# A change to a kernel

A Trainium2 kernel in Tile. Each change is traced through the code before it is run; then its result is given, and at the end why.

## The inputs

From the reference program:

~~~python
D_MODEL = 1024
BATCH = 1
SEQ = 1024
DEPTH = 1
MEM_LEN = 256
MIX_W = 512
N_BRANCH = 3
CONV_K = 3
SB_HEADS = 8
SB_HEAD_DIM = MIX_W // SB_HEADS
SB_BLOCK = 128
RWKV_HEADS = 8
RWKV_HEAD = MIX_W // RWKV_HEADS
DECAY_LORA = 64
ICLR_LORA = 64
GATE_LORA = 128
VRES_LORA = 32
DECAY_SCALE = math.exp(-0.5)
CA_HEADS = 4
CA_HEAD_DIM = D_MODEL // CA_HEADS
FFN_DIM = 2816
FFN_CONV_K = 3
RMS_EPS = 1e-6
GN_EPS = 64e-5
CONV_COLS = 3 * MIX_W
SB_COLS = 3 * MIX_W
GATE_COLS = N_BRANCH * D_MODEL
RWKV_COLS = 3 * MIX_W + DECAY_LORA + ICLR_LORA + GATE_LORA
COMB_COLS = CONV_COLS + SB_COLS + GATE_COLS + RWKV_COLS
OFF_SB = CONV_COLS
OFF_GATE = OFF_SB + SB_COLS
OFF_RWKV = OFF_GATE + GATE_COLS
kernel_name = "hybrid_gated_conv_stickbreak_rwkv7_block"
_drawn_inputs = setup_inputs
def setup_inputs(seed: int = 0) -> dict:
    key = jax.random.key(seed)
    ks = iter(jax.random.split(key, 48))
    def nrm(shape, scale):
        return jax.random.normal(next(ks), shape, jnp.float32) * scale
    def gain(shape):
        return 1.0 + nrm(shape, 0.02)
    L, Lv, D, W, F = DEPTH, DEPTH - 1, D_MODEL, MIX_W, FFN_DIM
    return {
        "x": nrm((BATCH, SEQ, D), 1.0),
        "mem": nrm((BATCH, MEM_LEN, D), 1.0),
        "norm_mix": gain((L, D)),
        "w_comb": nrm((L, D, COMB_COLS), D ** -0.5),
        "conv_w": nrm((L, CONV_K, W), 0.5),
        "mu_rwkv": jax.random.uniform(next(ks), (L, RWKV_COLS), jnp.float32),
        "w0": 0.5 + nrm((L, W), 0.5),
        "w_lora": nrm((L, DECAY_LORA, W), 0.1),
        "a0": nrm((L, W), 0.3),
        "a_lora": nrm((L, ICLR_LORA, W), 0.1),
        "g_lora": nrm((L, GATE_LORA, W), GATE_LORA ** -0.5),
        "k_k": 1.0 + nrm((L, W), 0.1),
        "k_a": 1.0 + nrm((L, W), 0.1),
        "r_k": nrm((L, RWKV_HEADS, RWKV_HEAD), 0.1),
        "lnx_w": gain((L, W)),
        "lnx_b": nrm((L, W), 0.02),
        "w_vres": nrm((Lv, D, VRES_LORA), D ** -0.5),
        "mu_vres": jax.random.uniform(next(ks), (Lv, VRES_LORA), jnp.float32),
        "v0": nrm((Lv, W), 0.3),
        "v_lora": nrm((Lv, VRES_LORA, W), 0.1),
        "branch_proj": nrm((L, N_BRANCH, W, D), W ** -0.5),
        "gate_b": nrm((L, N_BRANCH, D), 0.01),
        "w_mix_out": nrm((L, D, D), D ** -0.5),
        "norm_ca": gain((L, D)),
        "norm_mem": gain((L, D)),
        "ca_wq": nrm((L, D, D), D ** -0.5),
        "ca_wkv": nrm((L, D, 2 * D), D ** -0.5),
        "ca_wo": nrm((L, D, D), D ** -0.5),
        "norm_ffn": gain((L, D)),
        "ffn_up": nrm((L, D, 2 * F), D ** -0.5),
        "ffn_conv_w": nrm((L, FFN_CONV_K, 2 * F), 0.5),
        "ffn_conv_b": nrm((L, 2 * F), 0.02),
        "ffn_down": nrm((L, F, D), F ** -0.5),
        "norm_final": gain((D,)),
    }
def setup_inputs(seed=0):
    import zlib
    import numpy as np
    out = dict(_drawn_inputs(seed))
    spreads = {}
    factors = {'norm_mix': 2.794,
     'k_k': 8.0,
     'lnx_w': 8.0,
     'lnx_b': 8.0,
     'gate_b': 8.0,
     'norm_ca': 8.0,
     'norm_mem': 8.0,
     'norm_ffn': 5.396,
     'ffn_conv_b': 5.024,
     'norm_final': 2.842}
    for name, (base, spread) in spreads.items():
        noise = np.random.default_rng([zlib.crc32(name.encode()), seed]).standard_normal(out[name].shape)
        drawn = base * np.exp(spread * noise) if base else spread * noise
        out[name] = jnp.asarray(drawn.astype(out[name].dtype))
    for name, factor in factors.items():
        out[name] = (out[name] * factor).astype(out[name].dtype)
    return out
~~~

## The kernel

This version passes the check below. Parts that the changes do not touch are left out, as marked.

~~~python
import math
from contextlib import ExitStack
import concourse.bass as bass
import concourse.tile as tile
from concourse import mybir
from concourse.masks import make_identity
F32 = mybir.dt.float32
F32R = mybir.dt.float32r
AF = mybir.ActivationFunctionType
ALU = mybir.AluOpType
PSUM = bass.MemoryType.PSUM
DRAM = bass.MemoryType.DRAM
P = 128
D = 1024
T = 1024
KD = D // P
W = 512
MEM = 256
FF = 2816
NF = FF // P
NT = T // P
DS = math.exp(-0.5)
RMS_EPS = 1e-6
GN_EPS = 64e-5
OFF_SB = 3 * W
OFF_GATE = 6 * W
OFF_RWKV = OFF_GATE + 3 * D
SEG = 256
NSEG = T // SEG
CH = 64
CPS = SEG // CH
RIGHT = "right"
FILL_R = 22
FILL_S = 2
def hybrid_block(tc, A, out, dbg=None, stop=None):
    nc = tc.nc
    v_, s_, g_, pe = nc.vector, nc.scalar, nc.gpsimd, nc.tensor
    dma = nc.sync.dma_start
    root = ExitStack()
    def pool(stack, name, bufs=1, space=None):
        kw = dict(name=name, bufs=bufs)
        if space is not None:
            kw["space"] = space
        if space is not DRAM:
            kw["reuse_waits"] = "tile"
        return stack.enter_context(tc.tile_pool(**kw))
    def f32(ap):
        return ap.bitcast(F32)
    with root:
        const = pool(root, "const")
        pd = pool(root, "pd", 2, PSUM)
        pq = pool(root, "pq", 4, PSUM)
        dram = pool(root, "dram", 1, DRAM)
        def PD():
            return pd.tile([P, 1024], F32, name="pd")
        def PQ():
            return pq.tile([P, 512], F32, name="pq")
        gate_d = dram.tile([3, KD, P, T], F32, name="gate_d")
        y_d = dram.tile([3, P, 4, T], F32, name="y_d")
        AR_d = dram.tile([NSEG, P, 4, CPS, 2, CH], F32, name="AR_d")
        BK_d = dram.tile([NSEG, P, 4, CPS, 2, CH], F32, name="BK_d")
        v_d = dram.tile([P, 4, T], F32, name="v_d")
        bon_d = dram.tile([P, 4, T], F32, name="bon_d")
        g_d = dram.tile([P, 4, T], F32, name="g_d")
        ident = const.tile([P, P], F32, name="ident")
        make_identity(nc, ident)
        blk2 = const.tile([P, 2], F32, name="blk2")
        v_.memset(blk2, 0.0)
        v_.memset(blk2[0:64, 0:1], 1.0)
        v_.memset(blk2[64:128, 1:2], 1.0)
        bm = const.tile([P, P], F32, name="bm")
# ... lines 72 to 74 left out
        cmat = const.tile([P, P], F32, name="cmat")
        v_.scalar_tensor_tensor(cmat, bm, -1.0 / 64, ident, ALU.mult, ALU.add)
        gm = const.tile([P, P], F32, name="gm")
        g_.memset(gm, 1.0)
# ... lines 79 to 85 left out
        PC = const.tile([P, 4, 16], F32, name="PC")
        prm = const.tile([P, 78], F32, name="prm")
        prf = const.tile([P, 176], F32, name="prf")
        omm = const.tile([P, 14], F32, name="omm")
# ... lines 90 to 92 left out
        OF = {n: o for n, o, _ in prm_src}
        def flat(ap):
            n = len(ap.shape)
            names = " ".join("abcd"[:n])
            return ap.rearrange(f"{names} -> ({names})") if n > 1 else ap
        def params():
            with tc.tile_pool(name="prow", bufs=1, reuse_waits="tile") as pr:
                rows = pr.tile([78, P], F32, name="rows")
                for n, o, r in prm_src:
                    dma(rows[o:o + r, :], flat(A[n]).rearrange("(r p) -> r p", p=P))
                ps = PQ()
                pe.transpose(out=ps[:, 0:78], in_=rows, identity=ident[0:78, 0:78])
                s_.copy(prm, ps[:, 0:78])
                v_.tensor_scalar(omm, prm[:, 0:14], -1.0, 1.0, ALU.mult, ALU.add)
                cw = A["ffn_conv_w"][0]
                for half in range(2):
                    rf = pr.tile([88, P], F32, name=f"rf{half}")
                    if half == 0:
                        dma(rf, cw[0:2].rearrange("k (r p) -> (k r) p", p=P))
                    else:
                        dma(rf[0:44, :], cw[2].rearrange("(r p) -> r p", p=P))
                        dma(rf[44:88, :], A["ffn_conv_b"][0].rearrange("(r p) -> r p", p=P))
                    ps = PQ()
                    pe.transpose(out=ps[:, 0:88], in_=rf, identity=ident[0:88, 0:88])
                    s_.copy(prf[:, half * 88:half * 88 + 88], ps[:, 0:88])
        def col(name, j):
            return prm[:, OF[name] + j:OF[name] + j + 1]
        def bcast_row(pl, ap, name):
            t = pl.tile([P, D], F32, name=name)
            dma(t, ap.to_broadcast([P, D]))
            return t
        def rsqrt(pl, v, n):
            r = pl.tile([P, n], F32, name="rs", bufs=4)
            t = pl.tile([P, n], F32, name="rt", bufs=4)
            s_.activation(t, v, AF.Sqrt)
            v_.reciprocal(r, t)
            v_.tensor_tensor(t, r, r, ALU.mult)
            v_.tensor_tensor(t, t, v, ALU.mult)
            v_.tensor_scalar(t, t, -0.5, 1.5, ALU.mult, ALU.add)
            v_.tensor_tensor(r, r, t, ALU.mult)
            return r
        def rms_scale(pl, xt, gb, o):
            junk = pl.tile([P, D], F32, name="junk")
            ss = pl.tile([P, 1], F32, name="ss", bufs=4)
            s_.activation(junk, xt, AF.Square, accum_out=ss)
            xg = pl.tile([P, D], F32, name="xg", bufs=2)
            g_.tensor_tensor(xg, xt, gb, ALU.mult)
            v_.tensor_scalar(ss, ss, 1.0 / D, RMS_EPS, ALU.mult, ALU.add)
            rs = rsqrt(pl, ss, 1)
            v_.tensor_scalar(o, xg, rs, None, ALU.mult)
        def norm_T(pl, xt, gb, hi, lo, c0):
            xs = pl.tile([P, D], F32, name="xs", bufs=2)
            rms_scale(pl, xt, gb, xs)
            for b in range(2):
                ps = PQ()
                for j in range(4):
                    pe.transpose(out=ps[:, j * P:(j + 1) * P],
                                 in_=xs[:, (4 * b + j) * P:(4 * b + j + 1) * P], identity=ident)
                p3 = ps.rearrange("p (j t) -> p j t", j=4)
                h = hi[:, 4 * b:4 * b + 4, c0:c0 + P]
                s_.copy(h, p3)
                v_.tensor_tensor(lo[:, 4 * b:4 * b + 4, c0:c0 + P], p3, f32(h), ALU.subtract)
        def split_tile(pl, src, shape, lo_e="dve", tag="w", parts=2, rbufs=3):
            lo = pl.tile(shape, F32R, name=tag + "l")
            hi = pl.tile(shape, F32R, name=tag + "h")
            n = shape[1] // parts
            for q in range(parts):
                sl = slice(q * n, (q + 1) * n)
                raw = pl.tile([P, n] + list(shape[2:]), F32, name=tag + "r", bufs=rbufs)
                with tc.high_priority(offset=400):
                    dma(raw, src[:, sl])
                with tc.high_priority(offset=100):
                    s_.copy(hi[:, sl], raw)
                    (v_ if lo_e == "dve" else g_).tensor_tensor(lo[:, sl], raw, f32(hi[:, sl]),
                                                                ALU.subtract)
            return hi, lo
        def dense_fm(ps, wh, wl, xh, xl, nk, kw, half_outer=False):
            def three(k, h):
                o = ps[:, h * 512:(h + 1) * 512]
                pe.matmul(o, wh(k), xh(k, h), start=k == 0, stop=False)
                pe.matmul(o, wh(k), xl(k, h), start=False, stop=False)
                pe.matmul(o, wl(k), xh(k, h), start=False, stop=k == nk - 1)
# ... lines 175 to 189 left out
        xn_hi = xnp.tile([P, KD, T], F32R, name="xn_hi")
        xn_lo = xnp.tile([P, KD, T], F32R, name="xn_lo")
        w_comb = A["w_comb"][0].rearrange("(k p) c -> p k c", p=P)
        def proj(pl, c0, half_outer=False, **kw):
            wh, wl = split_tile(pl, w_comb[:, :, c0:c0 + P], [P, KD, P], **kw)
            ps = PD()
            dense_fm(ps, lambda k: wh[:, k, :], lambda k: wl[:, k, :],
                     lambda k, h: xn_hi[:, k, h * 512:(h + 1) * 512],
                     lambda k, h: xn_lo[:, k, h * 512:(h + 1) * 512], KD, None, half_outer)
            return ps
        wf = pool(mix, "wf", 2)
        params()
        with tc.tile_pool(name="start", bufs=1, reuse_waits="tile") as sp:
            gb = bcast_row(sp, A["norm_mix"][0:1, :], "gb")
            for i in range(NT):
                xt = sp.tile([P, D], F32, name="xt", bufs=8)
                dma(xt, A["x"][0, i * P:(i + 1) * P, :])
                norm_T(sp, xt, gb, xn_hi, xn_lo, i * P)
        def head_stats(src, st, c, tts):
            for tt in tts:
                pe.matmul(st[:, c(tt):c(tt) + 2], src(tt), blk2, start=True, stop=True)
        def bcast_T(pl, vals, tag):
            bc = pl.tile([P, 16, 64], F32, name=tag)
            s_.copy(bc, vals[:, 0:16][:, :, None].to_broadcast([P, 16, 64]))
            return bc
        with ExitStack() as st:
            wp = wf
            kp = pool(st, "kp", 1)
            lw = kp.tile([P, W], F32, name="lw")
            dma(lw[0:64, :], A["w_lora"][0])
            dma(lw[64:128, :], A["a_lora"][0])
            gw = kp.tile([P, W], F32, name="gw")
            dma(gw, A["g_lora"][0])
            rm = kp.tile([P, T], F32, name="rm")
            v_.memset(rm, 1.0)
            v_.memset(rm[:, ::CH], 0.0)
            def shifted(c, idx, tag, bufs=1, half_outer=False):
                ps = proj(wp, OFF_RWKV + c * P, half_outer)
                t = kp.tile([P, T], F32, name=tag, bufs=bufs)
                s_.activation(t, ps, AF.Identity, scale=omm[:, idx:idx + 1])
                v_.scalar_tensor_tensor(t[:, 1:T], ps[:, 0:T - 1], prm[:, idx:idx + 1],
                                        t[:, 1:T], ALU.mult, ALU.add)
                return t
# ... lines 233 to 236 left out
            def lora(w, x):
                ps = PD()
                for h in range(2):
                    pe.matmul(ps[:, h * 512:(h + 1) * 512], w, x[:, h * 512:(h + 1) * 512],
                              start=True, stop=True)
                return ps
            for p in range(4):
                cs_ = slice(p * P, (p + 1) * P)
                sg = kp.tile([P, T], F32, name="sg")
                s_.activation(sg, lora(lw[0:64, cs_], xl[0:64, :]), AF.Sigmoid,
                              bias=col("w0", p))
                a = kp.tile([P, T], F32, name="a", bufs=2)
                s_.activation(a, lora(lw[64:128, cs_], xl[64:128, :]), AF.Sigmoid,
                              bias=col("a0", p))
                gt = kp.tile([P, T], F32, name="gt")
                s_.copy(gt, lora(gw[:, cs_], xg))
                dma(g_d[:, p, :], gt)
                cs = kp.tile([P, T], F32, name="cs")
# ... lines 255 to 257 left out
                Pt = kp.tile([P, T], F32, name="Pt")
# ... lines 259 to 261 left out
                AR = kp.tile([P, 16, 2, CH], F32, name="AR")
                BK = kp.tile([P, 16, 2, CH], F32, name="BK")
                def c3(t):
                    return t.rearrange("p (c t) -> p c t", t=CH)
                k = shifted(4 + p, 4 + p, "k")
                kkr = kp.tile([P, T], F32, name="kkr")
                s_.activation(kkr, k, AF.Identity, scale=col("k_k", p))
                sq = kp.tile([P, T], F32, name="sq", bufs=2)
# ... lines 270 to 272 left out
                nv = kp.tile([P, 16], F32, name="nv", bufs=2)
                v_.tensor_copy(nv, stt[:, 0:16])
                nr = kp.tile([P, 16], F32, name="nr", bufs=2)
                s_.activation(nr, nv, AF.Sqrt)
                v_.tensor_scalar(nr, nr, 1e-30, None, ALU.max)
                ni = kp.tile([P, 16], F32, name="ni", bufs=2)
# ... lines 279 to 305 left out
                rk = kp.tile([P, T], F32, name="sq", bufs=2)
# ... lines 307 to 312 left out
                bon = kp.tile([P, T], F32, name="bon")
# ... lines 314 to 323 left out
        ftp = pool(mix, "ft", 2)
        def conv_tile(j):
            ps = proj(wf, W + j * P, lo_e="pool")
            u = ftp.tile([P, T], F32, name="ft")
            s_.copy(u, ps)
            ps = proj(wf, 2 * W + j * P, lo_e="pool")
            v_.tensor_tensor(u, ps, u, ALU.mult)
            t = ftp.tile([P, T], F32, name="ft")
            s_.activation(t, u, AF.Identity, scale=col("conv_w", 8 + j))
            v_.scalar_tensor_tensor(t[:, 1:T], u[:, 0:T - 1], col("conv_w", 4 + j), t[:, 1:T],
                                    ALU.mult, ALU.add)
            v_.scalar_tensor_tensor(t[:, 2:T], u[:, 0:T - 2], col("conv_w", j), t[:, 2:T],
                                    ALU.mult, ALU.add)
            ps = proj(wf, j * P, lo_e="pool")
            v_.tensor_tensor(t, ps, t, ALU.mult)
            dma(y_d[0][:, j, :], t)
        def gate_tile(n, j):
            ps = proj(wf, OFF_GATE + n * D + j * P, lo_e="pool")
            t = ftp.tile([P, T], F32, name="ft")
            s_.activation(t, ps, AF.Sigmoid, bias=col("gate_b", n * KD + j))
            dma(gate_d[n, j], t)
        fillers = [(lambda n=n, j=j: gate_tile(n, j)) for n in range(3) for j in range(KD)]
        fillers = fillers[:18] + [(lambda j=j: conv_tile(j)) for j in range(4)] + fillers[18:]
        def fill(n):
            for _ in range(min(n, len(fillers))):
                fillers.pop(0)()
        with ExitStack() as st:
            rp = pool(st, "rp", 1)
            S = rp.tile([P, 4, P], F32, name="S", bufs=2)
            v_.memset(S, 0.0)
            for s in range(NSEG):
                t0 = s * SEG
                AR = rp.tile([P, 4, CPS, 2, CH], F32, name="ARs")
                dma(AR.rearrange("p a c x t -> p (a c x t)"),
                    AR_d[s].rearrange("p a c x t -> p (a c x t)"))
                BK = rp.tile([P, 4, CPS, 2, CH], F32, name="BKs")
                dma(BK.rearrange("p a c x t -> p (a c x t)"),
                    BK_d[s].rearrange("p a c x t -> p (a c x t)"))
                v3 = rp.tile([P, 4, SEG + CH], F32, name="v3")
# ... lines 363 to 367 left out
                G = rp.tile([P, CPS, 8, P], F32, name="G")
# ... lines 369 to 380 left out
                n_d = dram.tile([2, 32, 32, 32], F32, name=f"n_d{s}")
                y3_d = dram.tile([3, 32, 32, 32], F32, name=f"y3_d{s}")
# ... lines 383 to 386 left out
                N = rp.tile([64, 32, 32], F32, name="slv", bufs=3)
                dma(N.rearrange("s i t -> s (i t)"), n_d.rearrange("b s i t -> (b s) (i t)"))
                Y = rp.tile([64, 32, 32], F32, name="slv", bufs=3)
                g_.memset(Y, 0.0)
                g_.memset(Y.rearrange("s i t -> s (i t)")[:, ::33], 1.0)
                for j in range(31, 0, -1):
                    n = 32 - j
                    tm = rp.tile([64, 256], F32, name="tm", bufs=2)
# ... lines 395 to 398 left out
                YT = rp.tile([32, 32, 32], F32, name="slv", bufs=3)
# ... lines 400 to 402 left out
                Y11T = rp.tile([32, 32, 32], F32, name="slv", bufs=3)
                dma(Y11T, y3_d[2].rearrange("s i t -> i s t"))
                Y22 = rp.tile([32, 32, 32], F32, name="slv", bufs=3)
# ... lines 406 to 410 left out
                Am = rp.tile([32, 32, 32], F32, name="slv", bufs=3)
# ... lines 412 to 427 left out
                ys = rp.tile([P, 4, SEG], F32, name="ys")
                for c in range(CPS):
                    BKT = rp.tile([P, 4, P], F32, name="BKT", bufs=2)
# ... lines 431 to 435 left out
                    UV = rp.tile([P, 8, 64], F32, name="UV", bufs=2)
# ... lines 437 to 441 left out
                    PCm = rp.tile([P, 4, P], F32, name="PCm")
# ... lines 443 to 452 left out
                    X = rp.tile([64, 8, 64], F32, name="X", bufs=2)
# ... lines 454 to 464 left out
                    S2 = rp.tile([P, 4, P], F32, name="S", bufs=2)
# ... lines 466 to 477 left out
                    S = S2
                cen = rp.tile([P, 4, SEG], F32, name="cen")
                sq = rp.tile([P, 4, SEG], F32, name="sqb")
# ... lines 481 to 492 left out
                nv = rp.tile([P, 16], F32, name="nv", bufs=2)
# ... lines 494 to 496 left out
                bon = rp.tile([P, 4, SEG], F32, name="bon")
                dma(bon, bon_d[:, :, t0:t0 + SEG])
                gt = rp.tile([P, 4, SEG], F32, name="gt")
                dma(gt, g_d[:, :, t0:t0 + SEG])
                for hf in range(2):
                    ps = PQ()
                    for q in range(2):
                        pr = 2 * hf + q
                        for tt in range(2):
                            pe.transpose(
                                out=ps[:, q * SEG + tt * P:q * SEG + (tt + 1) * P],
                                in_=bc[:, tt * 8 + 2 * pr:tt * 8 + 2 * pr + 2, :]
                                .rearrange("p a b -> p (a b)"), identity=ident)
                    c2 = cen[:, 2 * hf:2 * hf + 2, :].rearrange("p a t -> p (a t)")
                    v_.tensor_tensor(c2, ps, c2, ALU.mult)
                for pr in range(4):
                    g_.tensor_scalar(cen[:, pr, :], cen[:, pr, :], col("lnx_w", pr),
                                     col("lnx_b", pr), ALU.mult, ALU.add)
                g_.tensor_tensor(cen, cen, bon, ALU.add)
                v_.tensor_tensor(cen, cen, gt, ALU.mult)
                dma(y_d[2][:, :, t0:t0 + SEG], cen)
        fill(FILL_R)
        with ExitStack() as st:
            wp = wf
            sp = pool(st, "sb", 1)
            def sb_proj(p):
                ps = proj(wp, OFF_SB + 1024 + p * P)
                vf = sp.tile([P, T], F32, name="vf")
                s_.copy(vf, ps)
                vt = sp.tile([P, 8, 2, 2, 64], F32R, name=f"vt{p % 2}")
                for b in range(2):
                    ps = PQ()
                    for j in range(4):
                        pe.transpose(out=ps[:, j * P:(j + 1) * P],
# ... lines 531 to 538 left out
                for h in range(2):
                    a0, b0 = 64 * h, 64 - 64 * h
                    t = sp.tile([P, T], F32R, name=f"ks{p % 2}", bufs=2)
# ... lines 542 to 546 left out
                for h in range(2):
                    a0, b0 = 64 * h, 64 - 64 * h
                    t = sp.tile([P, T], F32R, name=f"qh{p % 2}", bufs=2)
                    u = sp.tile([P, T], F32R, name=f"ql{p % 2}", bufs=2)
# ... lines 551 to 557 left out
            def sb_att(p, vt, ks, qh, ql):
                yo = sp.tile([P, T], F32, name="yo")
                for h in range(2):
                    for m in range(4):
                        Zs = []
                        for i in (2 * m, 2 * m + 1):
# ... lines 564 to 570 left out
                            Z = sp.tile([P, T], F32, name="Z", bufs=3)
                            B = sp.tile([P, T], F32, name="B", bufs=2)
# ... lines 573 to 594 left out
                        for jj in range(m + 1):
# ... lines 596 to 601 left out
                            ah = sp.tile([P, 512], F32R, name="ah", bufs=3)
                            al = sp.tile([P, 512], F32R, name="al", bufs=3)
# ... lines 604 to 613 left out
                        tp = sp.tile([P, 256], F32, name="tp", bufs=2)
# ... lines 615 to 619 left out
            for p in range(4):
                sb_att(p, *cur)
                if p < 3:
                    cur = sb_proj(p + 1)
                fill(FILL_S)
        fill(len(fillers))
        mix.close()
        if dbg is not None:
            for nm, t in (("y", y_d), ("gate", gate_d)):
                if nm in dbg:
                    dma(dbg[nm], t)
        if stop == "mix":
            return
        hp = root.enter_context(tc.tile_pool(name="h", bufs=1, reuse_waits="tile", side=RIGHT))
        h = [hp.tile([P, D], F32, name=f"h{i}") for i in range(NT)]
        def accumulate(wp, acts, wrows, after=None):
            ws = [split_tile(wp, r, [P, D]) for r in wrows]
            n = len(acts)
            for i in range(NT):
                ps = PD()
                tk = slice(i * P, (i + 1) * P)
                for k in range(n):
                    (ah, al), (wh, wl) = acts[k], ws[k]
                    for c in range(2):
                        cs = slice(c * 512, (c + 1) * 512)
                        pe.matmul(ps[:, cs], ah[:, tk], wh[:, cs], start=k == 0, stop=False)
                        pe.matmul(ps[:, cs], ah[:, tk], wl[:, cs], start=False, stop=False)
                    for c in range(2):
                        cs = slice(c * 512, (c + 1) * 512)
                        pe.matmul(ps[:, cs], al[:, tk], wh[:, cs], start=False, stop=k == n - 1)
                v_.tensor_tensor(h[i], ps, h[i], ALU.add)
                if after is not None:
                    after(i)
        with ExitStack() as st:
            wp = pool(st, "wm", 4)
            mp = pool(st, "mg", 1)
            accp = pool(st, "mac", 1)
            acc = [accp.tile([P, T], F32, name=f"acc{j}") for j in range(KD)]
            ap = pool(st, "ma", 4)
            acts = []
            for ni, n in enumerate((0, 2, 1)):
                yh = mp.tile([P, 4, T], F32R, name="yh")
                yl = mp.tile([P, 4, T], F32R, name="yl")
                for k in range(4):
                    yr = mp.tile([P, T], F32, name="gt", bufs=3)
                    dma(yr, y_d[n][:, k, :])
                    s_.copy(yh[:, k, :], yr)
                    v_.tensor_tensor(yl[:, k, :], yr, f32(yh[:, k, :]), ALU.subtract)
                bp = A["branch_proj"][0, n].rearrange("(k p) c -> p k c", p=P)
                for j in range(KD):
                    if j % 2 == 0:
                        wh, wl = split_tile(wp, bp[:, :, j * P:(j + 2) * P], [P, 4, 2 * P])
                    gt = mp.tile([P, T], F32, name="gt", bufs=3)
                    dma(gt, gate_d[n, j])
                    ps = PD()
                    c0 = (j % 2) * P
                    dense_fm(ps, lambda k: wh[:, k, c0:c0 + P], lambda k: wl[:, k, c0:c0 + P],
                             lambda k, f: yh[:, k, f * 512:(f + 1) * 512],
                             lambda k, f: yl[:, k, f * 512:(f + 1) * 512], 4, None)
                    if ni == 0:
                        v_.tensor_tensor(acc[j], ps, gt, ALU.mult)
                    elif ni == 1:
                        v_.tensor_tensor(gt, ps, gt, ALU.mult)
                        g_.tensor_tensor(acc[j], acc[j], gt, ALU.add)
                    else:
                        v_.tensor_tensor(gt, ps, gt, ALU.mult)
                        v_.tensor_tensor(gt, acc[j], gt, ALU.add)
                        mh = ap.tile([P, T], F32R, name="mh")
                        ml = ap.tile([P, T], F32R, name="ml")
                        s_.copy(mh, gt)
                        v_.tensor_tensor(ml, gt, f32(mh), ALU.subtract)
                        acts.append((mh, ml))
                        if j == 3:
                            for i in range(NT):
                                dma(h[i], A["x"][0, i * P:(i + 1) * P, :])
                        if j % 4 == 3:
                            accumulate(wp, acts[j - 3:j + 1],
                                       [A["w_mix_out"][0, k * P:(k + 1) * P, :]
                                        for k in range(j - 3, j + 1)])
        def dbg_h(nm):
            if dbg is not None and nm in dbg:
                for i in range(NT):
                    dma(dbg[nm][i * P:(i + 1) * P, :], h[i])
        dbg_h("h1")
        if stop == "h1":
            return
        with ExitStack() as st:
            wp = pool(st, "wc", 3)
            cp = pool(st, "ca", 1)
            mk = cp.tile([P, 8, MEM], F32R, name="mk_hi")
            mkl = cp.tile([P, 8, MEM], F32R, name="mk_lo")
            mv = cp.tile([P, 2, D], F32R, name="mv_hi")
            mvl = cp.tile([P, 2, D], F32R, name="mv_lo")
            with ExitStack() as s2:
                mp = pool(s2, "memn", 1)
                mT = mp.tile([P, KD, MEM], F32R, name="mT_hi")
                mTl = mp.tile([P, KD, MEM], F32R, name="mT_lo")
                gb = bcast_row(mp, A["norm_mem"][0:1, :], "gb")
                for i in range(2):
                    mt = mp.tile([P, D], F32, name="mt", bufs=2)
                    dma(mt, A["mem"][0, i * P:(i + 1) * P, :])
                    norm_T(mp, mt, gb, mT, mTl, i * P)
                wkv = A["ca_wkv"][0].rearrange("(k p) c -> p k c", p=P)
                for c in range(16):
                    wh, wl = split_tile(wp, wkv[:, :, c * P:(c + 1) * P], [P, KD, P])
                    ps = PQ()
                    if c < 8:
                        for k in range(KD):
                            pe.matmul(ps[:, 0:MEM], wh[:, k, :], mT[:, k, :], start=k == 0,
                                      stop=False)
                            pe.matmul(ps[:, 0:MEM], wh[:, k, :], mTl[:, k, :], start=False,
                                      stop=False)
                            pe.matmul(ps[:, 0:MEM], wl[:, k, :], mT[:, k, :], start=False,
                                      stop=k == KD - 1)
                        s_.copy(mk[:, c, :], ps[:, 0:MEM])
                        v_.tensor_tensor(mkl[:, c, :], ps[:, 0:MEM], f32(mk[:, c, :]),
                                         ALU.subtract)
                    else:
                        for k in range(KD):
                            pe.matmul(ps[:, 0:MEM], wh[:, k, :], mT[:, k, :], start=k == 0,
                                      stop=False)
                            pe.matmul(ps[:, 0:MEM], wh[:, k, :], mTl[:, k, :], start=False,
                                      stop=False)
                            pe.matmul(ps[:, 0:MEM], wl[:, k, :], mT[:, k, :], start=False,
                                      stop=k == KD - 1)
                        vf = mp.tile([P, MEM], F32, name="vf", bufs=2)
                        s_.copy(vf, ps[:, 0:MEM])
                        ps = PQ()
                        for m in range(2):
                            pe.transpose(out=ps[:, m * P:(m + 1) * P], in_=vf[:, m * P:(m + 1) * P],
                                         identity=ident)
                        p3 = ps[:, 0:256].rearrange("p (m d) -> p m d", m=2)
                        hi = mv[:, :, (c - 8) * P:(c - 7) * P]
                        s_.copy(hi, p3)
                        v_.tensor_tensor(mvl[:, :, (c - 8) * P:(c - 7) * P], p3, f32(hi),
                                         ALU.subtract)
            hnp = pool(st, "hn", 1)
            hh = hnp.tile([P, KD, T], F32R, name="hn_hi")
            hl = hnp.tile([P, KD, T], F32R, name="hn_lo")
            with ExitStack() as s2:
                np_ = pool(s2, "can", 1)
                gb = bcast_row(np_, A["norm_ca"][0:1, :], "gb")
                for i in range(NT):
                    norm_T(np_, h[i], gb, hh, hl, i * P)
            ap = pool(st, "cact", 2)
            wq = A["ca_wq"][0].rearrange("(k p) c -> p k c", p=P)
            for hd in range(4):
                q = []
                for dt in range(2):
                    c = 2 * hd + dt
                    wh, wl = split_tile(wp, wq[:, :, c * P:(c + 1) * P], [P, KD, P])
                    ps = PD()
                    dense_fm(ps, lambda k: wh[:, k, :], lambda k: wl[:, k, :],
                             lambda k, f: hh[:, k, f * 512:(f + 1) * 512],
                             lambda k, f: hl[:, k, f * 512:(f + 1) * 512], KD, None,
                             half_outer=hd == 0)
                    qh = ap.tile([P, T], F32R, name="qh")
                    ql = ap.tile([P, T], F32R, name="ql")
                    s_.copy(qh, ps)
                    v_.tensor_tensor(ql, ps, f32(qh), ALU.subtract)
                    q.append((qh, ql))
                o = []
                for dt in range(2):
                    oh = ap.tile([P, T], F32R, name="oh")
                    ol = ap.tile([P, T], F32R, name="ol")
                    o.append((oh, ol))
                for f in range(2):
                    pT = [cp.tile([P, 2, 512], F32R, name=f"pT{x}") for x in range(2)]
                    for i2 in range(2):
                        ps = PQ()
                        e = cp.tile([P, 512], F32, name="e", bufs=2)
                        for x in range(2):
                            tk = slice((4 * f + 2 * i2 + x) * P, (4 * f + 2 * i2 + x + 1) * P)
                            oo = ps[:, x * 256:(x + 1) * 256]
                            for dt in range(2):
                                c = 2 * hd + dt
                                qh, ql = q[dt]
                                pe.matmul(oo, qh[:, tk], mk[:, c, :], start=dt == 0, stop=False)
                                pe.matmul(oo, qh[:, tk], mkl[:, c, :], start=False, stop=False)
                                pe.matmul(oo, ql[:, tk], mk[:, c, :], start=False, stop=dt == 1)
                        mx = cp.tile([P, 2], F32, name="mx", bufs=4)
                        v_.reduce_max(out=mx, in_=ps.rearrange("p (x m) -> p x m", x=2),
                                      axis=mybir.AxisListType.X)
                        v_.tensor_scalar(mx, mx, -1.0 / 16, None, ALU.mult)
                        sm = cp.tile([P, 2], F32, name="sm", bufs=4)
                        for x in range(2):
# ... lines 806 to 814 left out
                        for m in range(2):
                            for x in range(2):
                                pe.transpose(out=ps[:, m * 256 + x * P:m * 256 + (x + 1) * P],
                                             in_=e[:, x * 256 + m * P:x * 256 + (m + 1) * P],
                                             identity=ident)
                        p3 = ps.rearrange("p (m t) -> p m t", m=2)
                        hi = pT[0][:, :, i2 * 256:(i2 + 1) * 256]
                        s_.copy(hi, p3)
                        v_.tensor_tensor(pT[1][:, :, i2 * 256:(i2 + 1) * 256], p3, f32(hi),
                                         ALU.subtract)
                    for dt in range(2):
                        c = 2 * hd + dt
                        ps = PQ()
                        dsl = slice(c * P, (c + 1) * P)
                        for m in range(2):
                            pe.matmul(ps, mv[:, m, dsl], pT[0][:, m, :], start=m == 0, stop=False)
                            pe.matmul(ps, mv[:, m, dsl], pT[1][:, m, :], start=False, stop=False)
                            pe.matmul(ps, mvl[:, m, dsl], pT[0][:, m, :], start=False, stop=m == 1)
                        oh, ol = o[dt]
                        fs = slice(f * 512, (f + 1) * 512)
                        s_.copy(oh[:, fs], ps)
                        v_.tensor_tensor(ol[:, fs], ps, f32(oh[:, fs]), ALU.subtract)
                accumulate(wp, o, [A["ca_wo"][0, c * P:(c + 1) * P, :]
                               for c in (2 * hd, 2 * hd + 1)])
        dbg_h("h2")
        if stop == "h2":
            return
        with ExitStack() as st:
            wp = pool(st, "wu", 4)
            cp = pool(st, "ff", 1)
            hh = cp.tile([P, KD, T], F32R, name="hn_hi")
            hl = cp.tile([P, KD, T], F32R, name="hn_lo")
            with ExitStack() as s2:
                np_ = pool(s2, "ffn", 1)
                gb = bcast_row(np_, A["norm_ffn"][0:1, :], "gb")
                for i in range(NT):
                    norm_T(np_, h[i], gb, hh, hl, i * P)
            up = A["ffn_up"][0].rearrange("(k p) c -> p k c", p=P)
            ap = pool(st, "hid", 4)
            tp = pool(st, "ft2", 2)
            hp2 = pool(st, "fin", 1)
            gbf = bcast_row(hp2, A["norm_final"][None, :], "gbf")
            def final(i):
                ot = tp.tile([P, D], F32, name="u0")
                rms_scale(hp2, h[i], gbf, ot)
                dma(out[0, i * P:(i + 1) * P, :], ot)
            def up_conv(c, first, tag):
# ... lines 862 to 866 left out
                t = tp.tile([P, T], F32, name=tag)
# ... lines 868 to 876 left out
            for gi, gn in enumerate(groups):
                acts = []
                for _ in range(gn):
# ... lines 880 to 883 left out
                    ah = ap.tile([P, T], F32R, name="ah")
                    al = ap.tile([P, T], F32R, name="al")
# ... lines 886 to 892 left out
_INS = ['x', 'mem', 'norm_mix', 'w_comb', 'conv_w', 'mu_rwkv', 'w0', 'w_lora', 'a0', 'a_lora',
# ... lines 894 to 896 left out
_OUTS = [((1, T, D), 'float32')]
def kernel(**inputs):
# ... lines 899 to 905 left out
    for name in _INS:
        a = _np.ascontiguousarray(inputs[name])
        arrays[f"in_{name}_dram"] = a
        args[name] = nc.dram_tensor(f"in_{name}_dram", a.shape, _mybir.dt.from_np(a.dtype),
                                    kind="ExternalInput").ap()
    outs = [nc.dram_tensor(f"out_{i}_dram", shape, _mybir.dt.from_np(_np.dtype(dtype)),
# ... lines 912 to 917 left out
~~~

## The check

Each version is built for the chip and then run in the instruction-level simulator with its race detector on. The run must end, and the outputs must be finite and agree with the reference within bounds. A version can fail by a data race, a semaphore race, a deadlock, NaN or inf, wrong values, a read of memory that it has not written, or a refusal by the build. The simulator fills memory that was never written with NaN and refuses most reads of bytes that still belong to an earlier tile. Tile gives a tile its slot at its first write; tiles of one tag take their slots in the order in which the code first writes them, while other ready work may be reordered; a deadlock over slots is found when the kernel is built.

## Change 1, to the kernel above

~~~diff
--- before.py
+++ after.py
@@ -30,8 +30,8 @@
 CH = 64
 CPS = SEG // CH
 RIGHT = "right"
-FILL_R = 22
-FILL_S = 2
+FILL_R = 28
+FILL_S = 3
 def hybrid_block(tc, A, out, dbg=None, stop=None):
     nc = tc.nc
     v_, s_, g_, pe = nc.vector, nc.scalar, nc.gpsimd, nc.tensor
@@ -62,6 +62,8 @@
         v_d = dram.tile([P, 4, T], F32, name="v_d")
         bon_d = dram.tile([P, 4, T], F32, name="bon_d")
         g_d = dram.tile([P, 4, T], F32, name="g_d")
+        mk_d = dram.tile([P, 8, MEM], F32, name="mk_d")
+        mv_d = dram.tile([P, 2, D], F32, name="mv_d")
         ident = const.tile([P, P], F32, name="ident")
         make_identity(nc, ident)
         blk2 = const.tile([P, 2], F32, name="blk2")
@@ -198,13 +200,22 @@
                      lambda k, h: xn_lo[:, k, h * 512:(h + 1) * 512], KD, None, half_outer)
             return ps
         wf = pool(mix, "wf", 2)
-        params()
+        mst = ExitStack()
+        mnp = mst.enter_context(tc.tile_pool(name="memn", bufs=1, reuse_waits="tile", side=RIGHT))
+        mT = mnp.tile([P, KD, MEM], F32R, name="mT_hi")
+        mTl = mnp.tile([P, KD, MEM], F32R, name="mT_lo")
         with tc.tile_pool(name="start", bufs=1, reuse_waits="tile") as sp:
             gb = bcast_row(sp, A["norm_mix"][0:1, :], "gb")
             for i in range(NT):
                 xt = sp.tile([P, D], F32, name="xt", bufs=8)
                 dma(xt, A["x"][0, i * P:(i + 1) * P, :])
                 norm_T(sp, xt, gb, xn_hi, xn_lo, i * P)
+            params()
+            gb = bcast_row(sp, A["norm_mem"][0:1, :], "gbm")
+            for i in range(2):
+                xt = sp.tile([P, D], F32, name="xt", bufs=8)
+                dma(xt, A["mem"][0, i * P:(i + 1) * P, :])
+                norm_T(sp, xt, gb, mT, mTl, i * P)
         def head_stats(src, st, c, tts):
             for tt in tts:
                 pe.matmul(st[:, c(tt):c(tt) + 2], src(tt), blk2, start=True, stop=True)
@@ -342,8 +353,38 @@
             t = ftp.tile([P, T], F32, name="ft")
             s_.activation(t, ps, AF.Sigmoid, bias=col("gate_b", n * KD + j))
             dma(gate_d[n, j], t)
+        wkv = A["ca_wkv"][0].rearrange("(k p) c -> p k c", p=P)
+        def mem_k_tile(c):
+            wh, wl = split_tile(wf, wkv[:, :, c * P:(c + 1) * P], [P, KD, P], lo_e="pool")
+            ps = PD()
+            o = ps[:, 0:MEM]
+            for k in range(KD):
+                pe.matmul(o, wh[:, k, :], mT[:, k, :], start=k == 0, stop=False)
+                pe.matmul(o, wh[:, k, :], mTl[:, k, :], start=False, stop=False)
+                pe.matmul(o, wl[:, k, :], mT[:, k, :], start=False, stop=k == KD - 1)
+            t = ftp.tile([P, T], F32, name="ft")
+            s_.copy(t[:, 0:MEM], o)
+            dma(mk_d[:, c, :], t[:, 0:MEM])
+        def mem_v_tile(c):
+            cs = slice(D + c * 256, D + (c + 1) * 256)
+            w2 = [split_tile(wf, wkv[:, 4 * b:4 * b + 4, cs], [P, 4, 256], lo_e="pool")
+                  for b in range(2)]
+            ps = PD()
+            for m in range(2):
+                o = ps[:, m * 256:(m + 1) * 256]
+                mc = slice(m * P, (m + 1) * P)
+                for k in range(KD):
+                    wh, wl = w2[k // 4]
+                    pe.matmul(o, mT[:, k, mc], wh[:, k % 4, :], start=k == 0, stop=False)
+                    pe.matmul(o, mT[:, k, mc], wl[:, k % 4, :], start=False, stop=False)
+                    pe.matmul(o, mTl[:, k, mc], wh[:, k % 4, :], start=False, stop=k == KD - 1)
+            t = ftp.tile([P, T], F32, name="ft")
+            s_.copy(t[:, 0:512], ps[:, 0:512])
+            dma(mv_d[:, :, c * 256:(c + 1) * 256], t[:, 0:512].rearrange("p (m c) -> p m c", m=2))
         fillers = [(lambda n=n, j=j: gate_tile(n, j)) for n in range(3) for j in range(KD)]
-        fillers = fillers[:18] + [(lambda j=j: conv_tile(j)) for j in range(4)] + fillers[18:]
+        fillers = ([(lambda c=c: mem_k_tile(c)) for c in range(8)]
+                   + [(lambda c=c: mem_v_tile(c)) for c in range(4)]
+                   + [(lambda j=j: conv_tile(j)) for j in range(4)] + fillers)
         def fill(n):
             for _ in range(min(n, len(fillers))):
                 fillers.pop(0)()
@@ -516,6 +557,7 @@
                 v_.tensor_tensor(cen, cen, gt, ALU.mult)
                 dma(y_d[2][:, :, t0:t0 + SEG], cen)
         fill(FILL_R)
+        mst.close()
         with ExitStack() as st:
             wp = wf
             sp = pool(st, "sb", 1)
@@ -632,8 +674,8 @@
             return
         hp = root.enter_context(tc.tile_pool(name="h", bufs=1, reuse_waits="tile", side=RIGHT))
         h = [hp.tile([P, D], F32, name=f"h{i}") for i in range(NT)]
-        def accumulate(wp, acts, wrows, after=None):
-            ws = [split_tile(wp, r, [P, D]) for r in wrows]
+        def accumulate(wp, acts, wrows, after=None, tag="w"):
+            ws = [split_tile(wp, r, [P, D], tag=tag) for r in wrows]
             n = len(acts)
             for i in range(NT):
                 ps = PD()
@@ -651,17 +693,17 @@
                 if after is not None:
                     after(i)
         with ExitStack() as st:
-            wp = pool(st, "wm", 4)
+            wp = pool(st, "wm", 3)
             mp = pool(st, "mg", 1)
             accp = pool(st, "mac", 1)
             acc = [accp.tile([P, T], F32, name=f"acc{j}") for j in range(KD)]
             ap = pool(st, "ma", 4)
             acts = []
             for ni, n in enumerate((0, 2, 1)):
-                yh = mp.tile([P, 4, T], F32R, name="yh")
-                yl = mp.tile([P, 4, T], F32R, name="yl")
+                yh = mp.tile([P, 4, T], F32R, name="yh", bufs=2)
+                yl = mp.tile([P, 4, T], F32R, name="yl", bufs=2)
                 for k in range(4):
-                    yr = mp.tile([P, T], F32, name="gt", bufs=3)
+                    yr = mp.tile([P, T], F32, name="gt", bufs=2)
                     dma(yr, y_d[n][:, k, :])
                     s_.copy(yh[:, k, :], yr)
                     v_.tensor_tensor(yl[:, k, :], yr, f32(yh[:, k, :]), ALU.subtract)
@@ -669,7 +711,7 @@
                 for j in range(KD):
                     if j % 2 == 0:
                         wh, wl = split_tile(wp, bp[:, :, j * P:(j + 2) * P], [P, 4, 2 * P])
-                    gt = mp.tile([P, T], F32, name="gt", bufs=3)
+                    gt = mp.tile([P, T], F32, name="gt", bufs=2)
                     dma(gt, gate_d[n, j])
                     ps = PD()
                     c0 = (j % 2) * P
@@ -704,55 +746,7 @@
         if stop == "h1":
             return
         with ExitStack() as st:
-            wp = pool(st, "wc", 3)
-            cp = pool(st, "ca", 1)
-            mk = cp.tile([P, 8, MEM], F32R, name="mk_hi")
-            mkl = cp.tile([P, 8, MEM], F32R, name="mk_lo")
-            mv = cp.tile([P, 2, D], F32R, name="mv_hi")
-            mvl = cp.tile([P, 2, D], F32R, name="mv_lo")
-            with ExitStack() as s2:
-                mp = pool(s2, "memn", 1)
-                mT = mp.tile([P, KD, MEM], F32R, name="mT_hi")
-                mTl = mp.tile([P, KD, MEM], F32R, name="mT_lo")
-                gb = bcast_row(mp, A["norm_mem"][0:1, :], "gb")
-                for i in range(2):
-                    mt = mp.tile([P, D], F32, name="mt", bufs=2)
-                    dma(mt, A["mem"][0, i * P:(i + 1) * P, :])
-                    norm_T(mp, mt, gb, mT, mTl, i * P)
-                wkv = A["ca_wkv"][0].rearrange("(k p) c -> p k c", p=P)
-                for c in range(16):
-                    wh, wl = split_tile(wp, wkv[:, :, c * P:(c + 1) * P], [P, KD, P])
-                    ps = PQ()
-                    if c < 8:
-                        for k in range(KD):
-                            pe.matmul(ps[:, 0:MEM], wh[:, k, :], mT[:, k, :], start=k == 0,
-                                      stop=False)
-                            pe.matmul(ps[:, 0:MEM], wh[:, k, :], mTl[:, k, :], start=False,
-                                      stop=False)
-                            pe.matmul(ps[:, 0:MEM], wl[:, k, :], mT[:, k, :], start=False,
-                                      stop=k == KD - 1)
-                        s_.copy(mk[:, c, :], ps[:, 0:MEM])
-                        v_.tensor_tensor(mkl[:, c, :], ps[:, 0:MEM], f32(mk[:, c, :]),
-                                         ALU.subtract)
-                    else:
-                        for k in range(KD):
-                            pe.matmul(ps[:, 0:MEM], wh[:, k, :], mT[:, k, :], start=k == 0,
-                                      stop=False)
-                            pe.matmul(ps[:, 0:MEM], wh[:, k, :], mTl[:, k, :], start=False,
-                                      stop=False)
-                            pe.matmul(ps[:, 0:MEM], wl[:, k, :], mT[:, k, :], start=False,
-                                      stop=k == KD - 1)
-                        vf = mp.tile([P, MEM], F32, name="vf", bufs=2)
-                        s_.copy(vf, ps[:, 0:MEM])
-                        ps = PQ()
-                        for m in range(2):
-                            pe.transpose(out=ps[:, m * P:(m + 1) * P], in_=vf[:, m * P:(m + 1) * P],
-                                         identity=ident)
-                        p3 = ps[:, 0:256].rearrange("p (m d) -> p m d", m=2)
-                        hi = mv[:, :, (c - 8) * P:(c - 7) * P]
-                        s_.copy(hi, p3)
-                        v_.tensor_tensor(mvl[:, :, (c - 8) * P:(c - 7) * P], p3, f32(hi),
-                                         ALU.subtract)
+            wp = pool(st, "wc", 2)
             hnp = pool(st, "hn", 1)
             hh = hnp.tile([P, KD, T], F32R, name="hn_hi")
             hl = hnp.tile([P, KD, T], F32R, name="hn_lo")
@@ -761,9 +755,10 @@
                 gb = bcast_row(np_, A["norm_ca"][0:1, :], "gb")
                 for i in range(NT):
                     norm_T(np_, h[i], gb, hh, hl, i * P)
+            cp = pool(st, "ca", 1)
             ap = pool(st, "cact", 2)
             wq = A["ca_wq"][0].rearrange("(k p) c -> p k c", p=P)
-            for hd in range(4):
+            def q_proj(hd):
                 q = []
                 for dt in range(2):
                     c = 2 * hd + dt
@@ -778,6 +773,21 @@
                     s_.copy(qh, ps)
                     v_.tensor_tensor(ql, ps, f32(qh), ALU.subtract)
                     q.append((qh, ql))
+                return q
+            def attend(hd, q):
+                c2 = slice(2 * hd, 2 * hd + 2)
+                kr = cp.tile([P, 2, MEM], F32, name="kvr", bufs=2)
+                dma(kr, mk_d[:, c2, :])
+                mk = cp.tile([P, 2, MEM], F32R, name="mk_hi", bufs=2)
+                mkl = cp.tile([P, 2, MEM], F32R, name="mk_lo", bufs=2)
+                s_.copy(mk, kr)
+                v_.tensor_tensor(mkl, kr, f32(mk), ALU.subtract)
+                vr = cp.tile([P, 2, 256], F32, name="kvr", bufs=2)
+                dma(vr, mv_d[:, :, hd * 256:(hd + 1) * 256])
+                mv = cp.tile([P, 2, 256], F32R, name="mv_hi", bufs=2)
+                mvl = cp.tile([P, 2, 256], F32R, name="mv_lo", bufs=2)
+                s_.copy(mv, vr)
+                v_.tensor_tensor(mvl, vr, f32(mv), ALU.subtract)
                 o = []
                 for dt in range(2):
                     oh = ap.tile([P, T], F32R, name="oh")
@@ -792,11 +802,10 @@
                             tk = slice((4 * f + 2 * i2 + x) * P, (4 * f + 2 * i2 + x + 1) * P)
                             oo = ps[:, x * 256:(x + 1) * 256]
                             for dt in range(2):
-                                c = 2 * hd + dt
                                 qh, ql = q[dt]
-                                pe.matmul(oo, qh[:, tk], mk[:, c, :], start=dt == 0, stop=False)
-                                pe.matmul(oo, qh[:, tk], mkl[:, c, :], start=False, stop=False)
-                                pe.matmul(oo, ql[:, tk], mk[:, c, :], start=False, stop=dt == 1)
+                                pe.matmul(oo, qh[:, tk], mk[:, dt, :], start=dt == 0, stop=False)
+                                pe.matmul(oo, qh[:, tk], mkl[:, dt, :], start=False, stop=False)
+                                pe.matmul(oo, ql[:, tk], mk[:, dt, :], start=False, stop=dt == 1)
                         mx = cp.tile([P, 2], F32, name="mx", bufs=4)
                         v_.reduce_max(out=mx, in_=ps.rearrange("p (x m) -> p x m", x=2),
                                       axis=mybir.AxisListType.X)
@@ -823,9 +832,8 @@
                         v_.tensor_tensor(pT[1][:, :, i2 * 256:(i2 + 1) * 256], p3, f32(hi),
                                          ALU.subtract)
                     for dt in range(2):
-                        c = 2 * hd + dt
                         ps = PQ()
-                        dsl = slice(c * P, (c + 1) * P)
+                        dsl = slice(dt * P, (dt + 1) * P)
                         for m in range(2):
                             pe.matmul(ps, mv[:, m, dsl], pT[0][:, m, :], start=m == 0, stop=False)
                             pe.matmul(ps, mv[:, m, dsl], pT[1][:, m, :], start=False, stop=False)
@@ -834,14 +842,20 @@
                         fs = slice(f * 512, (f + 1) * 512)
                         s_.copy(oh[:, fs], ps)
                         v_.tensor_tensor(ol[:, fs], ps, f32(oh[:, fs]), ALU.subtract)
+                return o
+            q = q_proj(0)
+            for hd in range(4):
+                o = attend(hd, q)
+                if hd < 3:
+                    q = q_proj(hd + 1)
                 accumulate(wp, o, [A["ca_wo"][0, c * P:(c + 1) * P, :]
-                               for c in (2 * hd, 2 * hd + 1)])
+                                   for c in (2 * hd, 2 * hd + 1)], tag="o")
         dbg_h("h2")
         if stop == "h2":
             return
         with ExitStack() as st:
             wp = pool(st, "wu", 4)
-            cp = pool(st, "ff", 1)
+            cp = pool(st, "hn2", 1)
             hh = cp.tile([P, KD, T], F32R, name="hn_hi")
             hl = cp.tile([P, KD, T], F32R, name="hn_lo")
             with ExitStack() as s2:
~~~

### Trace

1. Inventory of the diff, in order:
   - `FILL_R` 22 to 28 and `FILL_S` 2 to 3.
   - New DRAM tiles `mk_d` and `mv_d`.
   - A RIGHT pool "memn" with `mT`/`mTl`; `params()` moved behind the x norms; the mem norms join pool "start" with tag `gbm`.
   - `mem_k_tile` and `mem_v_tile` use `wf` tags wl/wh/wr, `PD()` and tag `ft`; the filler list is rebuilt.
   - `mst.close()` after `fill(FILL_R)`.
   - `accumulate` gets `tag`; pool "wm" 4 to 3; `yh`/`yl` 1 to 2 slots; `gt` 3 to 2.
   - The old mem block is removed; "wc" 3 to 2; "ca" opens after the norms.
   - `q_proj`/`attend` are split, with `kvr`, `mk_hi`, `mk_lo`, `mv_hi`, `mv_lo` at bufs=2; tag "o" for the output weights.
   - Pool "ff" is renamed "hn2".

2. Filler counts. The list has 8 k tiles, 4 v tiles, 4 conv tiles and 24 gates, 40 in all. `fill(28)` pops the 16 mem and conv tiles and 12 gates. The four `fill(FILL_S)` calls pop 12 more. Does a mem tile run after `mst.close()`? All 12 mem tiles lie among the first 28, so every read of `mT` is traced before the close. All 40 are emitted before `mix.close()`.

3. Moved `params()`. Which reads of `prm` or `omm` come earlier now? `norm_T`, `rms_scale` and `rsqrt` read only `gb`, `ident` and their own tiles. The first printed readers are `shifted` and `col`, both after the "start" block. "prow" nests inside "start" and closes first, so the left stack stays LIFO. The new name `gbm` is a separate slot from `gb`.

4. Mem K filler. `wkv[:, :, c*P:(c+1)*P]` gives [128,8,128], 4096 B per tile, raw halves 2048 B. Output is `ps[:, 0:256]`, within bank 0 of a two-bank PD tile, one group with start at k=0 and stop at k=7. `s_.copy(t[:, 0:MEM], o)` writes exactly what the DMA to `mk_d[:, c, :]` reads. c=0 to 7 fill all 8 rows.

5. Mem V filler. Each call holds two split tiles [128,4,256] of 4096 B with `wf` at 2 slots, so both fit, and the next call's first tile waits only for this call's matmuls. The m=0 group covers columns 0:256 and ends at k=7 before m=1 starts on 256:512 of the same bank. The Trainium skill's PSUM page says `first_mm` clears bits over the whole bank but not data; group 0 is finished, so its sums survive. Product: mT[k, token].T @ w[k, column] gives [token, column], which is the layout `mv[:, m, dsl]` is later used as lhsT. Columns D + 256c for c=0..3 cover the value half.

6. Space where "memn" adds 16384 B to the recurrent phase. Shared: xn 65536, wf 16384+6144=22528, ft 8192, memn 16384, together 112640. Printed rp tiles: S 4096, ARs 8192, BKs 8192, v3 5120, G 16384, slv 12288, tm 2048, ys 4096, BKT 4096, UV 4096, PCm 2048, X 4096, cen 4096, sqb 4096, nv 128, bon 4096, gt 4096, plus rs/rt 512, together 91776. Printed const tiles come to about 3424. Sum 207840 against about 208 KiB. The printed lines fit by about 5 KiB; some lines are left out, so this is a residual risk and not a finding.

7. Mixing phase space: wm 24576+6144=30720, yh/yl 65536, gt 8192, acc 32768, ma 32768, h 32768, const 3424, total 206176. It fits.

8. Slots of "wm" at 3. Can every caller live with three? `branch_proj` holds one pair at a time, which is fine. At j=3 the call is `accumulate(wp, acts[j - 3:j + 1], ...)` with four rows, and its first line is `ws = [split_tile(wp, r, [P, D], tag=tag) for r in wrows]`. Default tag "w" gives tags wl and wh, each with the pool's 3 slots; `rbufs=3` concerns only the raw tile. Four hi tiles and four lo tiles are first written, and all are used in the loops below.

9. Running it by hand. ws[0], ws[1], ws[2] take the three slots of wh once the branch weights are done. ws[3] needs ws[0]'s slot. ws[0] is read by `pe.matmul(ps[:, cs], ah[:, tk], wh[:, cs], start=k == 0, ...)` at k=0 for every i from 0 to 7, so it is released only after i=7. At i=0, k=3 reads ws[3], and that sum carries the stop.

10. Could the scheduler run k=0 for all i first? `PD()` has bufs=2. i=0 and i=1 may each start a tile; i=2 needs the slot of i=0, which is released after `v_.tensor_tensor(h[i], ps, h[i], ALU.add)`. That add needs the k=3 matmul of i=0, hence ws[3]. ws[3] waits for ws[0]'s matmul at i=7, which waits for PD slots, which wait for ws[3]. The cycle closes on any order. The acts are not the issue: "ma" still has 4 slots for mh and ml.

11. Halved `gt` and doubled `yh`. `yr` lives for one k; `gt` lives for one j, ending at the split into mh and ml. Two slots suffice.

12. Cross attention. "wc" at 2 with tag "o": `accumulate` there has two rows, and oh/wh of tag o have 2 slots, so ws fits. `q_proj` makes two qh and two ql in "cact" with 2 slots; the next `q_proj(hd+1)` comes after `attend(hd)`, whose reads release them. `kvr` at 2 slots holds kr and vr, each consumed by its copy and subtraction. kr [128,2,256] matches `mk_d[:, c2, :]`; local `dt` indices match the slices. Reads of `mk_d`/`mv_d` follow their writes through tracked DRAM tiles. The `tk` and `pT` logic is unchanged. Softmax lines are left out.

13. Remaining: the closing of the RIGHT pool precedes the opening of "h", also RIGHT. dense_fm, sb_proj, sb_att, up_conv and kernel are partly left out, and nothing above rests on them.

14. Weighing. The fault that holds on every schedule is the slot cycle in the first `w_mix_out` accumulate: four live weight pairs on three slots, with PD at 2 barring an escape. The rp sum is only a possible refusal. The forecast is a deadlock over slots, found while the kernel is built.

Verdict before the run: it deadlocks (chance of passing: 3 in 100).

### Result

The version deadlocked.

~~~text
DeadlockException: Deadlock detected!
Tile wh_10647 (needed by I-10650, InstTensorCopy from kernel.py::167) is waiting for a slot of tag 'wh' (without tag= or offset=, a tile's tag is its name) of pool 'wm' (bufs=3); all of that tag's slots are held by wh_10617, wh_10627, wh_10637.
Tile wr_10870 (needed by I-10871, InstDMACopy from kernel.py::165) is waiting for a slot of tag 'wr' (without tag= or offset=, a tile's tag is its name) of pool 'wm' (bufs=3); all of that tag's slots are held by wr_10648, wr_10652, wr_10866.
Tile pd_10708 (needed by I-10709, InstMatmult from kernel.py::687) is waiting for a slot of tag 'pd' (without tag= or offset=, a tile's tag is its name) of pool 'pd' (bufs=2); all of that tag's slots are held by pd_10656, pd_10682.
Tile gt_10950 (needed by I-10951, InstDMACopy from kernel.py::715) is waiting for a slot of tag 'gt' (without tag= or offset=, a tile's tag is its name) of pool 'mg' (bufs=2); all of that tag's slots are held by gt_10874, gt_10907.
If the tiles on a line above must be live at the same time, raise bufs= for their tag or give some of them another tag.
  line 927, in kernel: with _tile.TileContext(nc) as tc:
~~~

## Trying a fix

Steps 8 to 10 found it: wh_10647 is the fourth row's hi tile, behind wh_10617, wh_10627 and wh_10637 in "wm" (bufs=3), while pd_10656 and pd_10682 block pd_10708. With every other size kept, four slots would exceed about 212,800 B (206176 + 8192 = 214368), so at most three rows may go per call.

~~~diff
--- before.py
+++ after.py
@@ -732,11 +732,11 @@
                         v_.tensor_tensor(ml, gt, f32(mh), ALU.subtract)
                         acts.append((mh, ml))
-                        if j == 3:
+                        if j == 1:
                             for i in range(NT):
                                 dma(h[i], A["x"][0, i * P:(i + 1) * P, :])
-                        if j % 4 == 3:
-                            accumulate(wp, acts[j - 3:j + 1],
+                        if j % 2 == 1:
+                            accumulate(wp, acts[j - 1:j + 1],
                                        [A["w_mix_out"][0, k * P:(k + 1) * P, :]
-                                        for k in range(j - 3, j + 1)])
+                                        for k in range(j - 1, j + 1)])
         def dbg_h(nm):
             if dbg is not None and nm in dbg:
~~~

Each call now needs two weight pairs on three slots, so every sum can stop and release its PD slot. The x rows reach `h` at j=1, before the first add. Four calls cover all eight rows; only the rounding order changes. No space is added. What remains is a hidden second fault: the recurrent phase has about 5 KiB spare, and the printed cross-attention tiles sum to about 212576 of about 212,800 B, with lines left out. Chance of passing: 80 in 100.

The patched version passed the check.

The patched version passed in the simulator but was not run on a chip, so the run confirms the cure for the check; the single run tests the earlier loads of `h` and the two-row calls together. It keeps every pool size of the change and gives up the four-row sums: `w_mix_out` now takes four calls and 32 additions into `h` instead of two calls and 16. The printed code shows no call outside the `w_mix_out` loop that the change leaves short of slots: cross attention passes two rows on two slots of each of the tags `oh` and `ol`.

## Why change 1 failed

The rule that decides the case, from the code and the message: tiles of one tag that are live together each need a slot. `accumulate` writes all its weight pairs before the loop that releases the first. Before the change `wp = pool(st, "wm", 4)` gave the four-row call exactly one slot per row.

On a chip. The build stops while the instructions are being ordered, so no program exists and nothing reaches a chip.

The trace in hindsight. The verdict was right. Steps 8 to 10 decided it, and they hold. Two details elsewhere are wrong: step 12 writes "oh/wh of tag o", but `split_tile` names the tiles `oh` and `ol` there, and step 11 calls `gt` halved, though it goes from three slots to two. The sums in steps 6 and 7 recount to 207840 and 206176 bytes. Step 6 left a space doubt because rp lines are left out; the patched version keeps those pools and passes, so that doubt is settled. Step 12 left the softmax lines unseen. The same pass covers them in the simulator, along with the moved `params()`, the mem fillers and the two-slot `gt`. The trace named no second fault, and the pass shows none.

To carry over. When a change lowers `bufs` of a pool, count for each caller the tiles of one tag that are created before the first is released, including list comprehensions such as the one in `accumulate`, and check whether the PSUM pool's slots let the outer loop finish without the last of them.
